# A change to a kernel

A Trainium2 kernel in raw Bass. Each change is traced through the code before it is run; then its result is given, and at the end why.

## The inputs

From the reference program:

~~~python
D_MODEL = 1024
BATCH = 1
SEQ = 512
DEPTH = 2
HEAD_DIM = 64
GROUP_HEADS = 4
GROUP_WIDTH = GROUP_HEADS * HEAD_DIM
N_GROUPS = 4
D_MIX = N_GROUPS * GROUP_WIDTH
NSA_HEADS = GROUP_HEADS
GDN_HEADS = GROUP_HEADS
MLSTM_HEADS = GROUP_HEADS
CMP_STRIDE = 16
CMP_BLOCK = 2 * CMP_STRIDE
CMP_HIDDEN = 256
SLC_BLOCK = 64
N_SLC = 16
N_LOCAL_SLC = 2
WINDOW = 512
Q_BLOCK = 128
FORCE = 1e6
N_BUCKETS = 32
MAX_DISTANCE = 128
SC_WIDTH = 3
GDN_CONV = 4
GDN_CHUNK = 64
MLSTM_CHUNK = 64
D_FF = 2816
N_SUBLAYERS = 3
EPS = 1e-6
D_IN = sum(s for _, s in IN_LAYOUT)
D_MIX_2 = D_MODEL
D_SGU = D_MIX_2 // 2
SGU_GROUPS = 4
SGU_GROUP_DIM = D_SGU // SGU_GROUPS
CHUNK = 128
D_ATTN = D_MIX_2 - D_SGU
N_HEADS = 4
HEAD_DIM_2 = D_ATTN // N_HEADS // 2
V_HEAD_DIM = 2 * HEAD_DIM_2
ROT_DIM = HEAD_DIM_2 // 4
ROPE_THETA = 500000.0
CONV_WIDTH = 3
D_IN_2 = 2 * D_SGU + 3 * D_ATTN
_first_inputs = second_inputs
_narrow_inputs = second_inputs
_drawn_inputs = setup_inputs
def setup_inputs(seed=0):
    out = dict(first_inputs(seed))
    for name, value in second_inputs(seed + 1).items():
        if name != "x":
            out[name + "_2"] = value
    return out
def setup_inputs(seed=0):
    import zlib
    import numpy as np
    out = dict(_drawn_inputs(seed))
    spreads = {}
    factors = {'q_norm_g': 8.0,
     'k_norm_g': 8.0,
     'gdn_norm_g': 8.0,
     'mlstm_norm_g': 8.0,
     'mix_norm_g': 2.828,
     'lambda_q1_2': 4.917,
     'lambda_k1_2': 3.483}
    for name, (base, spread) in spreads.items():
        noise = np.random.default_rng([zlib.crc32(name.encode()), seed]).standard_normal(out[name].shape)
        drawn = base * np.exp(spread * noise) if base else spread * noise
        out[name] = jnp.asarray(drawn.astype(out[name].dtype))
    for name, factor in factors.items():
        out[name] = (out[name] * factor).astype(out[name].dtype)
    return out
~~~

## The kernel

This version passes the check below. Parts that the changes do not touch are left out, as marked.

~~~python
from contextlib import ExitStack
import numpy as np
import concourse.bass as bass
from concourse import mybir
F32 = mybir.dt.float32
F32R = mybir.dt.float32r
I32 = mybir.dt.int32
ALU = mybir.AluOpType
ACT = mybir.ActivationFunctionType
AX = mybir.AxisListType
P = 128
T = 512
TT = T // P
D = 1024
KT = D // P
L = 2
FF = 2816
FT = FF // P
KH = FT // 2
EPS = 1e-6
NMOD = 9 * KT
N_NEXT = 3 * KT
ADA1 = 5 * KT // 2
ADA2 = 4 * KT // 2
U_UP1 = 0
# ... lines 26 to 33 left out
C_NORM = 0
C_ADAB = C_NORM + 3 * KT
# ... lines 36 to 46 left out
C_POS = C_SMA + 1
C_END1 = C_POS + 16
# ... lines 49 to 71 left out
H = 4
HD = 64
NB = 32
# ... lines 75 to 91 left out
    at = {}
# ... lines 93 to 161 left out
    at = {}
# ... lines 163 to 187 left out
X_ID, X_ONE, X_BO, X_CM, X_CMT, X_SA, X_CS, X_SG, X_EPS = 0, P, 2 * P, 3 * P, 4 * P, 5 * P, 5 * P + 4, 5 * P + 32, 5 * P + 33
# ... lines 189 to 194 left out
X_END = X_I2 + 32
WARM = 4
# ... lines 197 to 202 stand in the diff
    "h_hi": 24, "h_lo": 24, "mixc_in0": 16, "mixc_in1": 16, "mixc_in2": 16, "mixc_in3": 16, "pm": 30, "cv": 24,
# ... lines 204 to 314 left out
def build(nc, a, out):
    ctx = ExitStack()
    with ctx:
# ... lines 318 to 320 left out
        def place(name, shape, dt=F32, at=None):
            size = 4 * int(np.prod(shape[1:]))
            if at is None:
                at = top[0]
                top[0] += (size + 31) // 32 * 32
            return nc.alloc_sbuf_tensor_at(name, shape, dt, offset=at)
        TB = 4 * T
        o_h = base + KT * TB
        o_g = o_h + 2 * KT * TB
        xT = place("xT", [P, KT, T])
# ... lines 331 to 342 left out
        sumsq = place("sumsq", [P, T])
        sqt = place("sqt", [P, T])
        rstd = place("rstd", [P, T])
        xn = place("xn", [P, 2, T])
        hf = place("hf", [P, 2, T])
# ... lines 348 to 350 left out
        cst = place("cst", [P, X_END])
        pars = [place(f"par{i}", [P, max(C_END1, E_END)]) for i in range(2)]
        par = pars[0]
        mod = place("mod", [P, NMOD + N_NEXT])
        modA = place("modA", [P, 3 * KT])
# ... lines 356 to 359 left out
        bm = place("bm", [P, H, T])
        o_cst_end["cb"] = top[0]
        cb = place("cb", [P, TT, H, 32])
        tab = place("tab", [NB + 1, H])
        assert top[0] <= nc.sbuf_usable_end - 64, top[0] - nc.sbuf_usable_end
# ... lines 365 to 383 stand in the diff
        w2v = pmv("w2v", 33.25, [P, 2, HD])
# ... lines 385 to 478 left out
        ident = cst[:, X_ID:X_ID + P]
        ones = cst[:, X_ONE:X_ONE + P]
# ... lines 481 to 487 left out
        bank = [ctx.enter_context(nc.psum_tensor(f"bank{i}", [P, 512], F32)) for i in range(8)]
        def col(c, n=1):
            return par[:, c:c + n]
        def bc(ap, shape):
            return ap.broadcast_to(shape)
        S = Names()
        layer_sems = []
        names = {}
        def sem(name, layered=True):
            s = ctx.enter_context(nc.semaphore(name))
            if layered:
                layer_sems.append(s)
                names[s.num] = name
            return s
        S.const_in = sem("const_in", False)
        S.x_in = sem("x_in", False)
        S.x_turned = sem("x_turned", False)
        S.x_copied = sem("x_copied", False)
        S.tab_in = sem("tab_in", False)
        S.tab_set = sem("tab_set", False)
        S.bias_ps = sem("bias_ps", False)
        S.bias_sb = sem("bias_sb", False)
        S.bias_out = sem("bias_out", False)
        S.skew_in = sem("skew_in", False)
        S.bm_ps = sem("bm_ps", False)
        S.bm_set = sem("bm_set", False)
        S.cb_set = sem("cb_set", False)
        S.fin = sem("fin", False)
        S.stored0 = sem("stored0", False)
        S.stored1 = sem("stored1", False)
        S.pos_in = sem("pos_in", False)
        S.trig_v = sem("trig_v", False)
        S.trig_a = sem("trig_a", False)
        S.flat = sem("flat", False)
        S.t_hi = sem("t_hi", False)
        S.t_lo = sem("t_lo", False)
        S.cond = sem("cond", False)
# ... lines 525 to 530 stand in the diff
        S.w_hi = sem("w_hi")
        S.w_lo = sem("w_lo")
        S.w_used = sem("w_used")
        S.sil = sem("sil")
        S.g_mul = sem("g_mul")
        S.g_hi = sem("g_hi")
        S.g_lo = sem("g_lo")
        S.x_new = sem("x_new")
        S.x_half = sem("x_half")
        S.par_in = sem("par_in", False)
        S.ada_in0 = sem("ada_in0")
        S.ada_in1 = sem("ada_in1")
        S.ada_in2 = sem("ada_in2")
        S.ada_in3 = sem("ada_in3")
        S.ada_sum = sem("ada_sum")
        S.ada_done = sem("ada_done")
        S.mod_set = sem("mod_set")
        S.pool = sem("pool")
        S.sumsq = sem("sumsq")
        S.ms = sem("ms")
        S.ln = sem("ln")
        S.rstd = sem("rstd")
        S.last_sq = sem("last_sq")
        S.hf_a = sem("hf_a")
        S.hf = sem("hf")
        S.h_hi_a = sem("h_hi_a")
        S.h_hi = sem("h_hi")
        S.h_lo = sem("h_lo")
        S.mixc_in0 = sem("mixc_in0")
        S.mixc_in1 = sem("mixc_in1")
        S.mixc_in2 = sem("mixc_in2")
        S.mixc_in3 = sem("mixc_in3")
        S.pm = sem("pm")
        S.cv = sem("cv")
        S.conv_silu = sem("conv_silu")
        S.g_sig = sem("g_sig")
        S.sm_v = sem("sm_v")
        S.sm_a = sem("sm_a")
        S.ar_ps = sem("ar_ps")
        S.colp = sem("colp")
        S.b_pool = sem("b_pool")
        S.b_cv = sem("b_cv")
        S.b_ss = sem("b_ss")
        S.b_rs = sem("b_rs")
        S.n_sq = sem("n_sq")
        S.n_ss = sem("n_ss")
        S.n_rs = sem("n_rs")
        S.n_out = sem("n_out")
        S.d_nmp = sem("d_nmp")
        S.d_nm = sem("d_nm")
        S.d_vt = sem("d_vt")
        S.d_vd = sem("d_vd")
        S.d_one = sem("d_one")
        S.d_s = sem("d_s")
        S.d_wd = sem("d_wd")
        S.d_wt = sem("d_wt")
        S.d_nd = sem("d_nd")
        S.d_post = sem("d_post")
        S.d_sv = sem("d_sv")
        S.o_sq = sem("o_sq")
        S.o_v = sem("o_v")
        S.o_rs = sem("o_rs")
        S.o_t = sem("o_t")
        S.c_kt = sem("c_kt")
        S.c_v1 = sem("c_v1")
        S.c_vt = sem("c_vt")
        S.c_a = sem("c_a")
        S.c_bp = sem("c_bp")
        S.c_gp = sem("c_gp")
        S.c_grp = sem("c_grp")
        S.c_v2 = sem("c_v2")
        S.c_kk = sem("c_kk")
        S.c_kq = sem("c_kq")
        S.c_qd = sem("c_qd")
        S.c_xt = sem("c_xt")
        S.c_nk = sem("c_nk")
        S.c_z = sem("c_z")
        S.c_zc = sem("c_zc")
        S.c_xz = sem("c_xz")
        S.c_xu = sem("c_xu")
        S.c_zp = sem("c_zp")
        S.c_pu = sem("c_pu")
        S.c_u = sem("c_u")
        S.c_uc = sem("c_uc")
        S.c_w = sem("c_w")
        S.c_wc = sem("c_wc")
        S.c_wp = sem("c_wp")
        S.c_vn = sem("c_vn")
        S.c_o = sem("c_o")
        S.c_od = sem("c_od")
        S.c_sp = sem("c_sp")
        S.c_st = sem("c_st")
        S.a_x2 = sem("a_x2")
        S.a_x2h = sem("a_x2h")
        S.a_x2l = sem("a_x2l")
        S.a_v = sem("a_v")
        S.a_hid = sem("a_hid")
        S.a_v6 = sem("a_v6")
        S.a_yc = sem("a_yc")
        S.a_he = sem("a_he")
        S.a_kc = sem("a_kc")
        S.a_kcs = sem("a_kcs")
        S.a_kcr = sem("a_kcr")
        S.a_vt = sem("a_vt")
        S.a_cl = sem("a_cl")
        S.a_cv = sem("a_cv")
        S.a_ce = sem("a_ce")
        S.a_ct = sem("a_ct")
        S.a_ctc = sem("a_ctc")
        S.a_co = sem("a_co")
        S.a_s = sem("a_s")
        S.a_l = sem("a_l")
        S.a_nm = sem("a_nm")
        S.a_e = sem("a_e")
        S.a_t = sem("a_t")
        S.a_tc = sem("a_tc")
        S.a_pv = sem("a_pv")
        S.a_yv = sem("a_yv")
        S.y_hi = sem("y_hi")
        S.y_lo = sem("y_lo")
        S.w_in = [S.w_in0, S.w_in1]
        S.ws_in = S.ada_in0
        S.bs_in = S.ada_in1
        S.ws_set = S.b_pool
        S.lam_v = S.b_cv
        S.lam_ps = S.b_ss
        S.lam_e = S.b_rs
        S.gelu = S.conv_silu
        S.rot_ps = S.c_kt
        S.rot_cos = S.c_qd
        S.rot_sin = S.c_v1
        S.rot_x = S.c_v2
        S.va_t = S.d_vt
        S.va_sb = S.d_vd
        S.vg_t = S.c_vt
        S.vg_sb = S.c_a
        S.mixed = S.c_u
        S.mix_b = S.c_uc
        S.mix_y = S.c_w
        S.s_ps = S.a_s
        S.s_max = S.a_l
        S.s_neg = S.a_nm
        S.s_exp = S.a_e
        S.s_small = S.a_v
        S.s_diff = S.a_cv
        S.s_t = S.a_t
        S.s_tsb = S.a_tc
        S.s_val = S.a_pv
        S.s_y = S.a_yv
# ... lines 680 to 686 stand in the diff
        base = {}
        def begin(l):
            nonlocal par
            par = pars[l % 2]
            for s in layer_sems:
                base[s.num] = min(l, L) * FIRST_COUNTS.get(names[s.num], 0) + max(l - L, 0) * SECOND_COUNTS.get(names[s.num], 0)
        def at(s, n):
            return base[s.num] + n
        block = ctx.enter_context(nc.Block())
# ... lines 696 to 721 stand in the diff
                sp.dma_start(wR[n][:, 0:tiles, :], src).then_inc(S.w_in[n], 16)
# ... lines 723 to 726 left out
            def stream(ubase, count, w, l, tiles, third=False):
# ... lines 728 to 731 left out
                with sp.Fori(2 if third else 0, count // 2) as i:
                    for n in range(2):
                        unit(ubase + 2 * i + n, w[l, 2 * i + n], tiles, n)
            def stream_ada(ubase, w, aw, l, norm, turns, done):
                def tiles(t, parity, wait=True):
                    if wait:
                        sp.wait_ge(S.ada_done, at(S.ada_done, done + t - 1))
# ... lines 739 to 765 stand in the diff
                    for i in range(2):
                        unit(U_IN + 2 * n + i, a["w_mix"][l, 2 * n + i], KT, i)
# ... lines 768 to 808 left out
        def _(act):
            def hi(u, count, tiles, n, first=False):
                act.wait_ge(S.w_in[n], at(S.w_in[n], 16 * count))
                if not first:
                    act.wait_ge(S.w_used, at(S.w_used, u - 1))
                act.activation(wH[n][:, 0:tiles, :], wR[n][:, 0:tiles, :], ACT.Copy).then_inc(S.w_hi, 1)
            def hi_third(u):
                act.wait_ge(S.w_in[0], at(S.w_in[0], 16 * (u // 2 + 1)))
                act.activation(third[0][:, :, :], wR[0][:, 0:KT, :], ACT.Copy).then_inc(S.w_hi, 1)
            def seam_third(u):
                log_exp()
                act.wait_ge(S.w_in[0], at(S.w_in[0], 16 * (u // 2 + 1)))
# ... lines 821 to 827 stand in the diff
                    act.wait_ge(S.w_used, at(S.w_used, ubase + 2 * i + 1))
                    if later(at(S.g_mul, gbase + i)):
                        act.wait_ge(S.g_mul, at(S.g_mul, gbase + i))
                    act.activation(sil[:, :], bank[0][:, :], ACT.Silu).then_inc(S.sil, 1)
# ... lines 832 to 837 stand in the diff
            def plain(ubase, pairs, tiles, next_tiles, ahead=0, between=None):
                if ahead:
                    hi_ahead(ubase, 0, 1, tiles)
                with act.Fori(ahead, pairs - 1) as i:
# ... lines 842 to 856 left out
            def last_norm(n):
                for e, c in enumerate(HALVES):
                    act.wait_ge(S.ms, at(S.ms, 2 * n + e + 1))
                    inverse_root(rstd[:, c], bank[MS_BANK[e]][:, 0:W2], 1.0 / D, eps, S.rstd)
            def norm(n, sub, start=False):
                last_norm(n)
                for e, c in enumerate(HALVES):
                    if e:
                        act.wait_ge(S.hf, at(S.hf, KT * n + 1))
                    else:
                        act.wait_ge(S.hf_a, at(S.hf_a, n + 1))
                    act.activation(hH[:, 0, c], hf[:, 0, c], ACT.Identity,
                                   bias=mod[:, 3 * sub * KT:3 * sub * KT + 1]).then_inc(S.h_hi if e else S.h_hi_a, 1)
                for k in range(1, KT):
# ... lines 871 to 879 stand in the diff
            def inverse_root(dst, src, scale, bias, out):
# ... lines 881 to 989 left out
            def mix_c():
# ... lines 991 to 1020 left out
                for t in range(TT):
                    act.wait_ge(S.c_o, at(S.c_o, t + 1))
                    act.activation(OD[:, t, :], bank[5 + t % 2][:, 0:H * HD], ACT.Copy).then_inc(S.c_od, 1)
# ... lines 1024 to 1027 left out
            def mix_out():
# ... lines 1029 to 1031 left out
                for k, tile in enumerate(Y_TILES):
# ... lines 1033 to 1048 stand in the diff
                norm(1, 1)
# ... lines 1050 to 1137 left out
            def up2(ubase, next_tiles):
# ... lines 1139 to 1142 left out
                def turn(i, tiles):
                    if later(i):
                        hi_ahead(ubase, i, 0, tiles)
                    act.wait_ge(S.w_used, at(S.w_used, ubase + 2 * i + 1))
                    act.wait_ge(S.g_mul, at(S.g_mul, i))
                    last_tap(i, 0)
                    act.wait_ge(S.f_conv, at(S.f_conv, 4 * i + 2))
                    act.activation(sil[:, :], xn[:, 0, :], ACT.Silu).then_inc(S.sil, 1)
                    act.wait_ge(S.w_used, at(S.w_used, ubase + 2 * i + 2))
                    last_tap(i, 1)
                    hi_ahead(ubase, i, 1, tiles)
# ... lines 1154 to 1177 left out
            last_norm(0)
# ... lines 1179 to 1215 stand in the diff
                                  ALU.subtract).then_inc(S.w_lo, 1)
            def lo(u, tiles, n):
# ... lines 1218 to 1224 stand in the diff
                        dve.wait_ge(S.ada_in[s], at(S.ada_in[s], 8 * (done + i - parity) + 16))
                        dots(adaw[s][:, :], acc[:, parity, j:j + 1]).then_inc(S.ada_sum, 1)
                    dve.wait_ge(S.ada_sum, at(S.ada_sum, 2 * (done + i) + 2))
                    dve.tensor_copy(mod[:, bass.ds(N_NEXT + 2 * (done + i), 2)], acc[:, parity, :]).then_inc(S.ada_done, 1)
                def turn(i, tiles):
                    if later(i):
                        lo(ubase + 2 * i + 2, tiles, 0)
                    dve.wait_ge(S.sil, at(S.sil, gbase + i + 1))
                    dve.wait_ge(S.w_used, at(S.w_used, ubase + 2 * i + 2))
                    dve.tensor_tensor(gf[:, :], bank[1][:, :], sil[:, :], ALU.mult).then_inc(S.g_mul, 1)
                    dve.wait_ge(S.g_mul, at(S.g_mul, gbase + i + 1))
                    dve.tensor_copy(gH[:, i, :], gf[:, :]).then_inc(S.g_hi, 1)
                    dve.wait_ge(S.g_hi, at(S.g_hi, gbase + i + 1))
                    dve.tensor_tensor(gL[:, i, :], gf[:, :], gH[:, i, :].bitcast(F32), ALU.subtract).then_inc(S.g_lo, 1)
                    lo(ubase + 2 * i + 3, tiles, 1)
# ... lines 1240 to 1246 stand in the diff
                dve.wait_ge(S.ada_done, at(S.ada_done, done + turns))
                with dve.Fori(turns, FT - 1) as i:
                    turn(i, KT)
                turn(FT - 1, next_tiles)
            def add_to_x(m, b, sub):
                dve.scalar_tensor_tensor(xT[:, m, :], bank[b][:, :], gate[:, bass.ds(sub * KT + m, 1)],
                                         xT[:, m, :], ALU.mult, ALU.add).then_inc(S.x_new, 1)
            def add_last(b, sub):
                for e, c in enumerate(HALVES):
                    dve.scalar_tensor_tensor(xT[:, KT - 1, c], bank[b][:, c], gate[:, sub * KT + KT - 1:sub * KT + KT],
                                             xT[:, KT - 1, c], ALU.mult, ALU.add).then_inc(S.x_new if e else S.x_half, 1)
# ... lines 1258 to 1287 left out
            def project_in(ubase, count, bcol, next_tiles):
                def turn(i, tiles):
                    for n in range(2):
                        if n or later(i):
                            lo(ubase + 2 * i + n + 2, tiles, n)
                        dve.wait_ge(S.w_used, at(S.w_used, ubase + 2 * i + n + 1))
                        if bcol is None:
                            dve.tensor_copy(pm[:, 2 * i + n, :], bank[n][:, :]).then_inc(S.pm, 1)
                        else:
                            dve.tensor_scalar(pm[:, 2 * i + n, :], bank[n][:, :], par[:, bass.ds(bcol + 2 * i + n, 1)], None,
                                              ALU.add).then_inc(S.pm, 1)
# ... lines 1299 to 1302 left out
            def project_out(ubase, sub, next_tiles, ahead=None):
                def turn(i):
                    for n in range(2):
                        if n or later(i):
                            lo(ubase + 2 * i + n + 2, KT, n)
                        dve.wait_ge(S.w_used, at(S.w_used, ubase + 2 * i + n + 1))
                        add_to_x(2 * i + n, n, sub)
# ... lines 1310 to 1320 left out
            def norm(n, sub, start=False):
# ... lines 1322 to 1334 left out
                low(0, HALVES[1]).then_inc(S.h_lo, 1)
                for k in range(1, KT + 1):
                    if k < KT:
                        if k >= 2:
                            dve.wait_ge(S.h_lo, at(S.h_lo, KT * n + k - 1))
                        high(k)
# ... lines 1341 to 1349 stand in the diff
                if d == 0:
                    dve.tensor_scalar(dst, src, col(wcol + taps - 1), None, ALU.mult).then_inc(sem, 1)
# ... lines 1352 to 1405 left out
            def compressed_keys():
                dve.wait_ge(S.a_kcr, at(S.a_kcr, 1))
                for e in range(2):
                    r = slice(e * HD, (e + 1) * HD)
# ... lines 1410 to 1415 stand in the diff
                dve.wait_ge(S.a_cv, at(S.a_cv, 1))
# ... lines 1417 to 1508 left out
            def logits_a(n, h):
# ... lines 1510 to 1515 stand in the diff
                    dve.wait_ge(S.a_s, at(S.a_s, 4 * n + h + 1))
                    dve.tensor_tensor_reduce(LL[b][:, h, 0:w], bank[2 + h % 2][:, 0:w], bm[:, h, 384 - P * i:384 - P * i + w],
# ... lines 1518 to 1636 left out
            def mix_c():
# ... lines 1638 to 1729 left out
                for j in range(2):
                    y = pm[:, PB_B + j, :]
                    dve.scalar_tensor_tensor(y, y, col(C_MIXB + j), bank[2][:, :], ALU.mult, ALU.mult).then_inc(S.n_out, 1)
# ... lines 1733 to 1740 left out
            def scaled(s, done):
                dve.scalar_tensor_tensor(modA[:, s * KT:(s + 1) * KT], mod[:, (3 * s + 1) * KT:(3 * s + 2) * KT], 1.0,
                                         col(C_NORM + s * KT, KT), ALU.add, ALU.mult).then_inc(S.mod_set, 1)
# ... lines 1744 to 1749 stand in the diff
            def prepare1(l):
                begin(l)
                dve.wait_ge(S.par_in, 16 * (l + 1))
                dve.tensor_tensor(mod[:, 0:N_NEXT], mod[:, NMOD:NMOD + N_NEXT], col(C_ADAB, N_NEXT), ALU.add).then_inc(S.mod_set, 1)
                dve.wait_ge(S.mod_set, at(S.mod_set, 1))
                scaled(0, 1)
            def prepare2(l):
                begin(L + l)
                dve.wait_ge(S.par_in, 16 * (L + l + 1))
                dve.tensor_copy(modA[:, 0:2 * KT], par[:, E_NORM:E_NORM + 2 * KT]).then_inc(S.mod_set, 1)
                if l == 0:
                    dve.memset(mod[:, 0:4 * KT], 0.0)
                    dve.memset(gate[:, 0:2 * KT], 1.0).then_inc(S.flat, 1)
                    dve.wait_ge(S.flat, 1)
# ... lines 1764 to 1772 stand in the diff
                norm(1, 1)
# ... lines 1774 to 1780 left out
                dve.tensor_tensor(mod[:, c], mod[:, c], par[:, C_ADAB + 8 * KT:C_ADAB + NMOD], ALU.add).then_inc(S.mod_set, 1)
                dve.wait_ge(S.mod_set, at(S.mod_set, 8))
# ... lines 1783 to 1947 left out
            def up2(ubase, next_tiles):
# ... lines 1949 to 1955 left out
                def turn(i, tiles):
                    if later(i):
                        lo(ubase + 2 * i + 2, tiles, 0)
                    taps(i, 0)
                    taps(i, 1)
                    dve.wait_ge(S.sil, at(S.sil, i + 1))
                    dve.tensor_tensor(gf[:, :], xn[:, 1, :], sil[:, :], ALU.mult).then_inc(S.g_mul, 1)
                    lo(ubase + 2 * i + 3, tiles, 1)
                    dve.wait_ge(S.g_mul, at(S.g_mul, i + 1))
                    dve.tensor_copy(gH[:, i, :], gf[:, :]).then_inc(S.g_hi, 1)
                    dve.wait_ge(S.g_hi, at(S.g_hi, i + 1))
                    dve.tensor_tensor(gL[:, i, :], gf[:, :], gH[:, i, :].bitcast(F32), ALU.subtract).then_inc(S.g_lo, 1)
# ... lines 1968 to 1987 left out
            for k in range(KT):
                dve.scalar_tensor_tensor(xT[:, k, :], xT[:, k, :], e_fin[:, k:k + 1], rstd[:, :], ALU.mult,
                                         ALU.mult).then_inc(S.x_new, 1)
            for t in range(TT):
                for k in range(KT):
                    n = t * KT + k
                    dve.wait_ge(S.x_turned, KT + n + 1)
# ... lines 1995 to 2006 stand in the diff
                        pool.wait_ge(S.pool, at(S.pool, c + 2 * m))
                        pool.tensor_tensor(sumsq[:, :], sumsq[:, :], rstd[:, :], ALU.add).then_inc(S.pool, 1)
                        pool.wait_ge(S.pool, at(S.pool, c + 2 * m + 1))
                pool.sem_inc(S.sumsq, 1)
# ... lines 2011 to 2048 left out
            def mix_c():
# ... lines 2050 to 2062 left out
                pool.wait_ge(S.c_a, at(S.c_a, n_c_seg(TT * H)))
# ... lines 2064 to 2073 stand in the diff
                mix_c()
                head_out(2, S.c_od, TT)
                square_sum(KT, 2)
# ... lines 2077 to 2109 left out
        def _(pe):
            pe.wait_ge(S.const_in, 32)
            pe.wait_ge(S.x_in, 16)
            for k in range(KT):
                for t in range(TT):
                    mm = pe.transpose(bank[k][:, t * P:(t + 1) * P], xin[:, t, k * P:(k + 1) * P], ident)
                mm.then_inc(S.x_turned, 1)
            pe.wait_ge(S.tab_in, 64)
            pe.wait_ge(S.x_copied, KT)
            pe.matmul(bank[0][0:H, :], tab[:, :], OHR[:, 0:512], start=True, stop=True)
            pe.matmul(bank[1][0:H, 0:P], tab[:, :], OHR[:, 512:640], start=True, stop=True)
# ... lines 2121 to 2132 stand in the diff
                        pe.wait_ge(ready[0], at(ready[0], ready[1] + k + 1))
# ... lines 2134 to 2138 left out
            def first_two(u, ready):
                pe.wait_ge(S.w_lo, at(S.w_lo, u + 2))
                for k in range(KT):
                    pe.wait_ge(ready[0], at(ready[0], ready[1] + k + 1))
# ... lines 2143 to 2148 left out
            def products_third(o):
                for k in range(KT):
                    pe.matmul(o, third[0][:, k, :], hH[:, k, :], start=k == 0, stop=False)
# ... lines 2152 to 2158 stand in the diff
                    if third:
                        products_third(bank[0][:, :])
                    else:
                        products(bank[0][:, :], 0, KT, hH, hL, 0, True, True)
                    pe.wait_ge(S.w_lo, at(S.w_lo, ubase + 2 * i + 2))
                    pe.wait_ge(S.g_mul, at(S.g_mul, gbase + i))
# ... lines 2165 to 2170 stand in the diff
            def down(ubase, xbase, gdone):
                def tile(m, b):
                    for n in range(2):
                        pe.wait_ge(S.w_lo, at(S.w_lo, ubase + 2 * m + n + 1))
                        if isinstance(m, int) and m == 0:
                            pe.wait_ge(S.g_lo, at(S.g_lo, gdone - (0 if n else KH)))
                        if n == 0 and later(at(S.x_new, xbase + m - 1)):
                            pe.wait_ge(S.x_new, at(S.x_new, xbase + m - 1))
# ... lines 2179 to 2184 left out
            def project(ubase, pairs, out_sem, obase, ready):
                def turn(i, third=False):
                    for n in range(2):
                        pe.wait_ge(S.w_lo, at(S.w_lo, ubase + 2 * i + n + 1))
                        pe.wait_ge(out_sem, at(out_sem, obase + 2 * i + n - 1))
                        if third and n == 0:
                            products_third(bank[n][:, :])
                        else:
                            products(bank[n][:, :], n, KT, hH, hL, 0, True, True)
                first_two(ubase, ready)
                turn(1, True)
# ... lines 2196 to 2201 stand in the diff
            def mean_square(n, seam=True):
                pe.wait_ge(S.sumsq, at(S.sumsq, n + 1))
                for e, c in enumerate(HALVES):
                    pe.matmul(bank[MS_BANK[e]][:, 0:W2], ones, sumsq[:, c], start=True, stop=False)
                for e, c in enumerate(HALVES):
                    pe.wait_ge(S.last_sq, at(S.last_sq, 2 * n + e + 1))
# ... lines 2208 to 2215 stand in the diff
                    pe.matmul(o, wL[n][:, k, :], hH[:, k, :], start=False, stop=False)
# ... lines 2217 to 2489 left out
            def mix_c_scan():
# ... lines 2491 to 2508 left out
                for t in range(TT):
# ... lines 2510 to 2530 left out
                    if t == 0:
                        head_out(1, YA, 0)
                        for j in range(2):
                            pe.wait_ge(S.b_pool, at(S.b_pool, n_b_sq(j + 1)))
                            mm = pe.matmul(bank[2][:, :], ones, pm[:, PB_C + j, :], start=j == 0, stop=j == 1)
# ... lines 2536 to 2544 stand in the diff
                mix_c_scan()
                project(U_OUT, KT // 2, S.x_new, KT, (S.y_lo, 0))
                mean_square(2)
                up(U_UP2, FT, (S.h_lo, 2 * KT))
# ... lines 2549 to 2650 left out
            def up2(ubase, ready):
                def turn(i, third=False):
                    for half in range(2):
                        pe.wait_ge(S.w_lo, at(S.w_lo, ubase + 2 * i + half + 1))
                        pe.wait_ge(S.f_conv, at(S.f_conv, 4 * i - 2 + 2 * half))
                        if third and half == 0:
                            products_third(bank[half][:, :])
                        else:
                            products(bank[half][:, :], half, KT, hH, hL, 0, True, True)
# ... lines 2660 to 2749 left out
def layout(inputs):
# ... lines 2751 to 2772 left out
    first = ada[:, 0:N_NEXT]
# ... lines 2774 to 2813 left out
~~~

## The check

Each version is built for the chip and then run in the instruction-level simulator with its race detector on. The run must end, and the outputs must be finite and agree with the reference within bounds. A version can fail by a data race, a semaphore race, a deadlock, NaN or inf, wrong values, a read of memory that it has not written, or a refusal by the build. The simulator fills memory that was never written with NaN and refuses most reads of bytes that still belong to an earlier tile.

## Change 1, to the kernel above

~~~diff
--- before.py
+++ after.py
@@ -197,6 +197,7 @@
 W2 = T // 2
 HALVES = (slice(0, W2), slice(W2, T))
 MS_BANK = (6, 5)
+ADA_PARTS = ((0, 4), (4, 8), (8, 14), (14, 16))
 FIRST_COUNTS = {"w_in0": 1328, "w_in1": 1328, "w_hi": 166, "w_lo": 166, "w_used": 166, "sil": 44, "g_mul": 44, "g_hi": 44,
     "g_lo": 44, "x_new": 24, "ada_in0": 288, "ada_in1": 288, "ada_in2": 288, "ada_in3": 288, "ada_sum": 72,
     "ada_done": 36, "mod_set": 9, "pool": 39, "sumsq": 3, "ms": 6, "ln": 19, "rstd": 6, "last_sq": 6, "hf": 24,
@@ -365,19 +366,21 @@
         pm = place("pm", [P, 2 * FT, T], at=o_g)
         ht = place("ht", [P, 2 * KT, T], at=o_h)
         xin = place("xin", [P, TT, D], at=o_g + 13 * TB)
-        ada0 = [place(f"ada0{j}", [P, KT, D], at=at) for j, at in enumerate((o_g + 28 * TB, o_h, o_g + 28 * TB))]
+        ada0 = [place(f"ada0{j}", [P, KT, D], at=at) for j, at in enumerate((o_g + 28 * TB, o_h))]
+        adag = [place("adag0", [P, KT - 1, D], at=o_g + 28 * TB), place("adag1", [P, 1, D], at=o_g + 10 * TB)]
         adaw = [place(f"adaw{j}", [P, D], at=at)
                 for j, at in enumerate((o_misc - 4 * TB, o_misc - 2 * TB, o_g + 20 * TB, o_g + 42 * TB))]
         def pmv(name, tile, shape, dt=F32):
             return place(name, shape, dt, at=o_g + int(tile * TB))
         def htv(name, tile, shape, dt=F32):
             return place(name, shape, dt, at=o_h + int(tile * TB))
-        OHR = pmv("ohr", 0, [NB + 1, 640])
-        OHF = pmv("ohf", 2, [NB + 1, 1056])
-        FLIP = pmv("flip", 5, [P, P])
-        SKEW = pmv("skew", 6, [P, H, T])
-        CROW = pmv("crow", 10, [H, 1056])
-        CSKEW = pmv("cskew", 21, [P, H, 896])
+        OHR = pmv("ohr", 5, [NB + 1, 640])
+        OHF = pmv("ohf", 6.25, [NB + 1, 1056])
+        FLIP = pmv("flip", 9, [P, P])
+        SKEW = pmv("skew", 5, [P, H, T])
+        BROW = pmv("brow", 9.25, [H, 640])
+        CROW = pmv("crow", 10.5, [H, 1056])
+        CSKEW = pmv("cskew", 13, [P, H, 896])
         LM = pmv("LM", 30, [P, 7, P])
         RS = pmv("RS", 31.75, [P, T])
         w2k = pmv("w2k", 32.75, [P, 2, P])
@@ -525,6 +528,10 @@
         S.ada0_in0 = sem("ada0_in0", False)
         S.ada0_in1 = sem("ada0_in1", False)
         S.ada0_in2 = sem("ada0_in2", False)
+        S.ada0_in3 = sem("ada0_in3", False)
+        S.gate_in = sem("gate_in", False)
+        S.sq0 = sem("sq0", False)
+        S.sq0_used = sem("sq0_used", False)
         S.ada0_done = sem("ada0_done", False)
         S.w_in0 = sem("w_in0")
         S.w_in1 = sem("w_in1")
@@ -680,7 +687,7 @@
         S.f_tap = S.c_z
         S.f_conv = S.c_xu
         S.ada_in = [S.ada_in0, S.ada_in1, S.ada_in2, S.ada_in3]
-        S.ada0_in = [S.ada0_in0, S.ada0_in1, S.ada0_in2]
+        S.ada0_in = [S.ada0_in0, S.ada0_in1, S.ada0_in2, S.ada0_in3]
         S.stored = [S.stored0, S.stored1]
         bias_dram = nc.dram_tensor("bias_by_distance", (H, 640), F32, kind="Internal").ap()
         cbias_dram = nc.dram_tensor("bias_by_distance_up", (H, 1056), F32, kind="Internal").ap()
@@ -696,26 +703,19 @@
         @block.sync
         def _(sp):
             sp.dma_start(cst[:, :], a["cst"]).then_inc(S.const_in, 16)
+            sp.dma_start(xin[:, :, :], a["x"].rearrange("(t p) d -> p t d", p=P)).then_inc(S.x_in, 16)
             sp.dma_start(cond[:, :], bc(a["c"], [P, D])).then_inc(S.const_in, 16)
-            sp.dma_start(xin[:, :, :], a["x"].rearrange("(t p) d -> p t d", p=P)).then_inc(S.x_in, 16)
             sp.wait_ge(S.tab_set, 1)
             sp.dma_start(tab[0:NB, :], a["t5_table"]).then_inc(S.tab_in, 16)
             sp.dma_start(OHR[:, :], a["c_ohr"]).then_inc(S.tab_in, 16)
             sp.dma_start(OHF[:, :], a["c_ohf"]).then_inc(S.tab_in, 16)
             sp.dma_start(FLIP[:, :], a["c_flip"]).then_inc(S.tab_in, 16)
-            sp.dma_start(ada0[0][:, :, :], a["ada_first"][:, 0:KT]).then_inc(S.ada0_in[0], 16)
-            sp.wait_ge(S.bias_sb, 1)
-            sp.dma_start(bias_dram, hf[0:H, :, :].rearrange("p a b -> p (a b)")[:, 0:640]).then_inc(S.bias_out, 16)
-            sp.dma_start(cbias_dram, CROW[:, :]).then_inc(S.bias_out, 16)
-            sp.wait_ge(S.bias_out, 32)
-            sp.dma_start(SKEW[:, :, :], bass.AP(bias_dram.tensor, 0, [[1, P], [640, H], [1, T]])).then_inc(S.skew_in, 16)
-            sp.dma_start(CSKEW[:, :, :], bass.AP(cbias_dram.tensor, 0, [[1, P], [1056, H], [1, 896]])).then_inc(S.skew_in, 16)
-            sp.dma_start(ada0[1][:, :, :], a["ada_first"][:, KT:2 * KT]).then_inc(S.ada0_in[1], 16)
-            sp.wait_ge(S.ada0_done, 1)
-            sp.dma_start(ada0[2][:, :, :], a["ada_first"][:, 2 * KT:3 * KT]).then_inc(S.ada0_in[2], 16)
-            sp.wait_ge(S.bm_set, H)
-            sp.wait_ge(S.cb_set, 1)
-            sp.wait_ge(S.x_turned, KT)
+            def ada_part(c):
+                t0, t1 = ADA_PARTS[c]
+                j = t0 // KT
+                sp.dma_start(ada0[j][:, t0 - j * KT:t1 - j * KT, :], a["ada_first"][:, t0:t1]).then_inc(S.ada0_in[c], 16)
+            for c in range(3):
+                ada_part(c)
             def unit(u, src, tiles, n, first=False):
                 if not first:
                     sp.wait_ge(S.w_lo, at(S.w_lo, u - 1))
@@ -739,27 +739,42 @@
                     for j in range(2):
                         s = 2 * parity + j
                         sp.dma_start(adaw[s][:, :], aw[l, 2 * t + j]).then_inc(S.ada_in[s], 16)
+                start = ubase == 0 and l == 0
                 for n in range(2):
-                    unit(ubase + n, w[l, n], KT, n, ubase == 0 and l == 0)
+                    unit(ubase + n, w[l, n], KT, n, start)
+                if start:
+                    sp.dma_start(par[:, 0:C_END1], a["par1"][l]).then_inc(S.par_in, 16)
+                    ada_part(3)
+                    sp.wait_ge(S.bias_sb, 1)
+                    sp.dma_start(bias_dram, BROW[:, :]).then_inc(S.bias_out, 16)
+                    sp.dma_start(cbias_dram, CROW[:, :]).then_inc(S.bias_out, 16)
                 def turn(t, parity, ada):
                     for n in range(2):
                         unit(ubase + 2 * t + n, w[l, 2 * t + n], KT, n)
                     if ada:
                         tiles(t, parity)
                 turn(1, 1, False)
+                if start:
+                    sp.wait_ge(S.bias_out, 32)
+                    sp.wait_ge(S.x_turned, KT)
+                    sp.dma_start(SKEW[:, :, :], bass.AP(bias_dram.tensor, 0, [[1, P], [640, H], [1, T]])).then_inc(S.skew_in, 16)
+                    sp.dma_start(CSKEW[:, :, :], bass.AP(cbias_dram.tensor, 0, [[1, P], [1056, H], [1, 896]])).then_inc(S.skew_in, 16)
                 sp.wait_ge(S.h_lo, at(S.h_lo, KT * (norm + 1)))
                 if ubase or l:
                     third_split()
                 tiles(0, 0, False)
                 tiles(1, 1, False)
-                with sp.Fori(1, turns // 2) as i:
+                if start:
+                    turn(2, 0, True)
+                    sp.dma_start(adag[0][:, :, :], a["ada_first"][:, 2 * KT:3 * KT - 1]).then_inc(S.gate_in, 16)
+                    sp.dma_start(adag[1][:, :, :], a["ada_first"][:, 3 * KT - 1:3 * KT]).then_inc(S.gate_in, 16)
+                    turn(3, 1, True)
+                with sp.Fori(2 if start else 1, turns // 2) as i:
                     for e in range(2):
                         turn(2 * i + e, e, True)
                 with sp.Fori(turns, FT) as i:
                     turn(i, 0, False)
             def layer1(l):
-                if l == 0:
-                    sp.dma_start(par[:, 0:C_END1], a["par1"][l]).then_inc(S.par_in, 16)
                 stream_ada(U_UP1, a["ffn1_w13"], a["ada_w1"], l, 0, ADA1, 0)
                 stream(U_DN1, 2 * KT, a["ffn1_w2"], l, KH)
                 for n in range(2):
@@ -821,7 +836,7 @@
                 act.activation(third[0][:, :, :], wR[0][:, 0:KT, :], ACT.Copy).then_inc(S.t_hi, 1)
             def hi_ahead(ubase, i, n, tiles):
                 hi(ubase + 2 * i + n + 2, ubase // 2 + i + 2, tiles, n)
-            def up(ubase, gbase, next_tiles):
+            def up(ubase, gbase, next_tiles, between=None):
                 def turn(i, tiles):
                     if later(i):
                         hi_ahead(ubase, i, 0, tiles)
@@ -832,6 +847,8 @@
                     hi_ahead(ubase, i, 1, tiles)
                 act.preload_act_table(ACT.Silu)
                 turn(0, KT)
+                if between:
+                    between()
                 with act.Fori(1, FT - 1) as i:
                     turn(i, KT)
                 turn(FT - 1, next_tiles)
@@ -871,9 +888,6 @@
                     act.wait_ge(S.hf, at(S.hf, KT * n + k + 1))
                     act.activation(hH[:, k, :], hf[:, k % 2, :], ACT.Identity,
                                    bias=mod[:, 3 * sub * KT + k:3 * sub * KT + k + 1]).then_inc(S.h_hi, 1)
-                    if start and k == 2:
-                        for b in range(2):
-                            hi(b, 1, KT, b, True)
                 if start:
                     hi_third(2)
             logs = [0]
@@ -1033,16 +1047,39 @@
                     act.activation(hH[:, k, :], pm[:, tile, :], ACT.Copy).then_inc(S.y_hi, 1)
             act.wait_ge(S.const_in, 32)
             act.activation(cond[:, :], cond[:, :], ACT.Silu).then_inc(S.cond, 1)
-            act.wait_ge(S.x_copied, KT)
-            act.activation(sqt[:, :], xT[:, KT - 1, :], ACT.Square).then_inc(S.last_sq, 2)
+            for k in range(KT):
+                act.wait_ge(S.x_turned, k + 1)
+                act.activation(xT[:, k, :], bank[k][:, :], ACT.Copy).then_inc(S.x_copied, 1)
+            for k in range(KT):
+                if k >= 2:
+                    act.wait_ge(S.sq0_used, k - 1)
+                act.wait_ge(S.x_copied, k + 1)
+                mm = act.activation((sumsq, sqt)[k % 2][:, :], xT[:, k, :], ACT.Square)
+                if k < KT - 1:
+                    mm.then_inc(S.sq0, 1)
+                else:
+                    mm.then_inc(S.last_sq, 2)
+            act.wait_ge(S.bias_ps, 1)
+            act.activation(BROW[:, 0:512], bank[0][0:H, :], ACT.Copy)
+            act.activation(BROW[:, 512:640], bank[1][0:H, 0:P], ACT.Copy)
+            for b, c, w in ((2, 0, 512), (3, 512, 512), (4, 1024, 32)):
+                mm = act.activation(CROW[:, c:c + w], bank[b][0:H, 0:w], ACT.Copy)
+            mm.then_inc(S.bias_sb, 1)
             log_exp()
+            begin(0)
+            for b in range(2):
+                hi(b, 1, KT, b, True)
+            def bias_tables():
+                for h in range(H):
+                    act.wait_ge(S.bm_ps, h + 1)
+                    act.activation(bm[:, h, :], bank[4 + h][:, :], ACT.Copy).then_inc(S.bm_set, 1)
             def layer1(l):
                 logs[0] = 0
                 if l:
                     seam_third(2)
                     last_square(0, 0)
                 norm(0, 0, l == 0)
-                up(U_UP1, 0, KH)
+                up(U_UP1, 0, KH, None if l else bias_tables)
                 plain(U_DN1, KT, KH, KT)
                 seam_third(U_IN + 2)
                 last_square(1, KT)
@@ -1179,37 +1216,18 @@
         @block.vector
         def _(dve):
             dve.memset(tab[:, :], MASKED).then_inc(S.tab_set, 1)
-            for k in range(KT):
-                dve.wait_ge(S.x_turned, k + 1)
-                dve.tensor_copy(xT[:, k, :], bank[k][:, :]).then_inc(S.x_copied, 1)
             def dots(w, dst):
                 return dve.tensor_tensor_reduce(w, w, cond[:, :], 1.0, 0.0, ALU.mult, ALU.add, dst)
             dve.wait_ge(S.cond, 1)
-            def first(j):
-                dve.wait_ge(S.ada0_in[j], 16)
-                for t in range(KT):
-                    mm = dots(ada0[j][:, t, :], mod[:, NMOD + j * KT + t:NMOD + j * KT + t + 1])
+            def first(c):
+                dve.wait_ge(S.ada0_in[c], 16)
+                for t in range(*ADA_PARTS[c]):
+                    mm = dots(ada0[t // KT][:, t % KT, :], mod[:, NMOD + t:NMOD + t + 1])
                 mm.then_inc(S.ada0_done, 1)
-            dve.wait_ge(S.bias_ps, 1)
-            brow = hf[0:H, :, :].rearrange("p a b -> p (a b)")
-            dve.tensor_copy(brow[:, 0:512], bank[0][0:H, :])
-            dve.tensor_copy(brow[:, 512:640], bank[1][0:H, 0:P])
-            for b, c, w in ((2, 0, 512), (3, 512, 512), (4, 1024, 32)):
-                mm = dve.tensor_copy(CROW[:, c:c + w], bank[b][0:H, 0:w])
-            mm.then_inc(S.bias_sb, 1)
-            first(0)
-            dve.wait_ge(S.skew_in, 32)
-            sk = CSKEW[:, :, :].rearrange("p h (c s) -> p c h s", s=16)
-            for n in range(32):
-                c = 31 - n
-                mm = dve.tensor_copy(cb[:, :, :, n], sk[:, c:c + 8 * TT - 7:8, :, 0])
-            mm.then_inc(S.cb_set, 1)
-            for h in range(H):
-                dve.wait_ge(S.bm_ps, h + 1)
-                dve.tensor_copy(bm[:, h, :], bank[4 + h][:, :]).then_inc(S.bm_set, 1)
-            first(1)
-            first(2)
-            dve.wait_ge(S.ada0_done, 3)
+            def first_gate(t):
+                mm = dots((adag[0][:, t, :] if t < KT - 1 else adag[1][:, 0, :]), mod[:, NMOD + 2 * KT + t:NMOD + 2 * KT + t + 1])
+                if t == KT - 1:
+                    mm.then_inc(S.ada0_done, 1)
             def lo_third(u):
                 dve.wait_ge(S.w_hi, at(S.w_hi, u + 1))
                 dve.tensor_tensor(third[1][:, :, :], wR[0][:, 0:KT, :], third[0][:, :, :].bitcast(F32),
@@ -1218,7 +1236,7 @@
                 dve.wait_ge(S.w_hi, at(S.w_hi, u + 1))
                 dve.tensor_tensor(wL[n][:, 0:tiles, :], wR[n][:, 0:tiles, :], wH[n][:, 0:tiles, :].bitcast(F32),
                                   ALU.subtract).then_inc(S.w_lo, 1)
-            def up(ubase, gbase, next_tiles, turns, done):
+            def up(ubase, gbase, next_tiles, turns, done, start=False):
                 def columns(i, parity):
                     for j in range(2):
                         s = 2 * parity + j
@@ -1240,7 +1258,22 @@
                 for e in range(2):
                     turn(e, KT)
                     columns(e, e)
-                with dve.Fori(1, turns // 2) as i:
+                if start:
+                    dve.wait_ge(S.gate_in, 32)
+                    for e in range(4):
+                        turn(2 + e, KT)
+                        columns(2 + e, e % 2)
+                        first_gate(2 * e)
+                        first_gate(2 * e + 1)
+                    dve.wait_ge(S.ada0_done, 5)
+                    c = slice(2 * KT, 3 * KT)
+                    dve.tensor_tensor(mod[:, c], mod[:, NMOD + 2 * KT:NMOD + 3 * KT], par[:, C_ADAB + 2 * KT:C_ADAB + 3 * KT],
+                                      ALU.add).then_inc(S.ada0_done, 1)
+                    dve.wait_ge(S.ada0_done, 6)
+                    set_gate(0)
+                    dve.wait_ge(S.mod_set, at(S.mod_set, 3))
+                    dve.wait_ge(S.cb_set, 1)
+                with dve.Fori(3 if start else 1, turns // 2) as i:
                     for e in range(2):
                         turn(2 * i + e, KT)
                         columns(2 * i + e, e)
@@ -1341,9 +1374,6 @@
                     if k > 1:
                         dve.wait_ge(S.h_hi, at(S.h_hi, KT * n + k))
                         low(k - 1).then_inc(S.h_lo, 1)
-                    if start and k == 2:
-                        for b in range(2):
-                            lo(b, KT, b)
                 if start:
                     lo_third(2)
             def conv(dst, src, wcol, taps, sem, n, d):
@@ -1410,6 +1440,7 @@
                     mm = dve.scalar_tensor_tensor(KCB[r, e, :], KCF[r, :], par[r, C_KG:C_KG + 1], KCQ[r, :], ALU.mult, ALU.mult)
                 mm.then_inc(S.a_v, 1)
             def compressed_max():
+                dve.wait_ge(S.cb_set, 1)
                 dve.wait_ge(S.a_cl, at(S.a_cl, 1))
                 dve.tensor_tensor(LC[:, :, :, :], bank[5][:, :].rearrange("p (t h n) -> p t h n", t=TT, h=H), cb[:, :, :, :],
                                   ALU.add).then_inc(S.a_cv, 1)
@@ -1510,6 +1541,8 @@
                 i, b = n // 2, n % 2
                 if n < 2 * TT:
                     w = (i + 1) * P
+                    if n == 0 and h == 0:
+                        dve.wait_ge(S.bm_set, H)
                     if n >= 2 and h == 0:
                         dve.wait_ge(S.a_t, at(S.a_t, 4 * (n - 1)))
                         dve.wait_ge(S.a_e, at(S.a_e, 4 * (n - 1)))
@@ -1744,6 +1777,20 @@
                 if s < 2:
                     set_gate(s)
                 dve.wait_ge(S.mod_set, at(S.mod_set, done + (2 if s < 2 else 1)))
+            def prepare_start():
+                begin(0)
+                for c in range(3):
+                    first(c)
+                for b in range(2):
+                    lo(b, KT, b)
+                dve.wait_ge(S.par_in, 16)
+                first(3)
+                dve.wait_ge(S.ada0_done, 4)
+                dve.tensor_tensor(mod[:, 0:2 * KT], mod[:, NMOD:NMOD + 2 * KT], col(C_ADAB, 2 * KT), ALU.add).then_inc(S.mod_set, 1)
+                dve.wait_ge(S.mod_set, at(S.mod_set, 1))
+                dve.scalar_tensor_tensor(modA[:, 0:KT], mod[:, KT:2 * KT], 1.0, col(C_NORM, KT), ALU.add,
+                                         ALU.mult).then_inc(S.mod_set, 1)
+                dve.wait_ge(S.mod_set, at(S.mod_set, 2))
             def set_gate(s):
                 dve.tensor_scalar(gate[:, s * KT:(s + 1) * KT], mod[:, (3 * s + 2) * KT:(3 * s + 3) * KT],
                                   1.0 if s == 1 else 0.5, None, ALU.mult).then_inc(S.mod_set, 1)
@@ -1764,9 +1811,9 @@
                 dve.wait_ge(S.mod_set, at(S.mod_set, 1))
             def layer1(l):
                 if l == 0:
-                    prepare1(0)
+                    prepare_start()
                 norm(0, 0, l == 0)
-                up(U_UP1, 0, KH, ADA1, 0)
+                up(U_UP1, 0, KH, ADA1, 0, l == 0)
                 c = slice(N_NEXT, 8 * KT)
                 dve.tensor_tensor(mod[:, c], mod[:, c], par[:, C_ADAB + N_NEXT:C_ADAB + 8 * KT], ALU.add).then_inc(S.mod_set, 1)
                 down(U_DN1, 0, KT, lambda: scaled(1, 4))
@@ -1995,12 +2042,10 @@
                     dve.tensor_copy(xin[:, t, k * P:(k + 1) * P], bank[n % 4][:, 0:P]).then_inc(S.fin, 1)
         @block.gpsimd
         def _(pool):
-            pool.wait_ge(S.x_copied, KT)
             def square_sum(xbase, n):
                 c = (2 * KT - 3) * n
                 for m in range(KT - 1):
-                    if xbase is not None:
-                        pool.wait_ge(S.x_new, at(S.x_new, xbase + m + 1))
+                    pool.wait_ge(S.x_new, at(S.x_new, xbase + m + 1))
                     dst = rstd if m else sumsq
                     pool.tensor_tensor(dst[:, :], xT[:, m, :], xT[:, m, :], ALU.mult).then_inc(S.pool, 1)
                     if m:
@@ -2064,10 +2109,21 @@
                 pool.wait_ge(S.c_v2, at(S.c_v2, n_c_nn(H)))
                 for k in range(1, 7):
                     level(k)
+            def compressed_bias():
+                pool.wait_ge(S.skew_in, 32)
+                sk = CSKEW[:, :, :].rearrange("p h (c s) -> p c h s", s=16)
+                for n in range(32):
+                    c = 31 - n
+                    mm = pool.tensor_copy(cb[:, :, :, n], sk[:, c:c + 8 * TT - 7:8, :, 0])
+                mm.then_inc(S.cb_set, 1)
             def layer1(l):
-                square_sum(-KT if l else None, 0)
                 if l:
+                    square_sum(-KT, 0)
                     lo_third()
+                else:
+                    pool.sem_inc(S.pool, 2 * KT - 3)
+                    pool.sem_inc(S.sumsq, 1)
+                    compressed_bias()
                 square_sum(0, 1)
                 lo_third()
                 mixers_in()
@@ -2121,12 +2177,22 @@
             for b, c, w in ((2, 0, 512), (3, 512, 512), (4, 1024, 32)):
                 mm = pe.matmul(bank[b][0:H, 0:w], tab[:, :], OHF[:, c:c + w], start=True, stop=True)
             mm.then_inc(S.bias_ps, 1)
-            pe.wait_ge(S.skew_in, 32)
-            pe.wait_ge(S.bias_sb, 1)
-            for h in range(H):
-                pe.matmul(bank[4 + h][:, :], FLIP[:, :], SKEW[:, h, :], start=True, stop=True).then_inc(S.bm_ps, 1)
-            pe.wait_ge(S.bm_set, H)
-            pe.wait_ge(S.cb_set, 1)
+            buf = (sumsq, sqt)
+            for k in range(KT):
+                if k < KT - 1:
+                    pe.wait_ge(S.sq0, k + 1)
+                else:
+                    pe.wait_ge(S.last_sq, 2)
+                for e, c in enumerate(HALVES):
+                    mm = pe.matmul(bank[MS_BANK[e]][:, 0:W2], ones, buf[k % 2][:, c], start=k == 0, stop=k == KT - 1)
+                    if k == KT - 1:
+                        mm.then_inc(S.ms, 1)
+                if k < KT - 1:
+                    mm.then_inc(S.sq0_used, 1)
+            def bias_tables():
+                pe.wait_ge(S.skew_in, 32)
+                for h in range(H):
+                    pe.matmul(bank[4 + h][:, :], FLIP[:, :], SKEW[:, h, :], start=True, stop=True).then_inc(S.bm_ps, 1)
             def products(o, n, tiles, rH, rL, k0, start, stop, ready=None):
                 for k in range(tiles):
                     if ready:
@@ -2152,7 +2218,7 @@
                     pe.matmul(o, third[1][:, k, :], hH[:, k, :], start=False, stop=False)
                     mm = pe.matmul(o, third[0][:, k, :], hL[:, k, :], start=False, stop=k == KT - 1)
                 mm.then_inc(S.w_used, 1)
-            def up(ubase, gbase, ready):
+            def up(ubase, gbase, ready, between=None):
                 def turn(i, third=False):
                     pe.wait_ge(S.w_lo, at(S.w_lo, ubase + 2 * i + 1))
                     pe.wait_ge(S.sil, at(S.sil, gbase + i))
@@ -2165,6 +2231,8 @@
                     products(bank[1][:, :], 1, KT, hH, hL, 0, True, True)
                 first_two(ubase, ready)
                 third_ready()
+                if between:
+                    between()
                 turn(1, True)
                 with pe.Fori(2, FT) as i:
                     turn(i)
@@ -2196,6 +2264,9 @@
                 with pe.Fori(2, pairs) as i:
                     turn(i)
             thirds = [0]
+            def warm(count):
+                for _ in range(count):
+                    pe.matmul(bank[7][:, 0:2 * P], ident, cst[:, 0:2 * P], start=True, stop=True)
             def third_ready():
                 if thirds[0]:
                     pe.wait_ge(S.t_lo, thirds[0])
@@ -2208,8 +2279,7 @@
                     pe.matmul(bank[MS_BANK[e]][:, 0:W2], ones, sqt[:, c], start=False, stop=True).then_inc(S.ms, 1)
                 if seam:
                     thirds[0] += 1
-                    for _ in range(WARM):
-                        pe.matmul(bank[7][:, 0:2 * P], ident, cst[:, 0:2 * P], start=True, stop=True)
+                    warm(WARM)
             def quarter(o, n, q):
                 for k in range(2 * q, 2 * q + 2):
                     pe.matmul(o, wH[n][:, k, :], hH[:, k, :], start=k == 0, stop=False)
@@ -2536,9 +2606,15 @@
                         mm.then_inc(S.b_ss, 1)
                 head_out(2)
             def layer1(l):
-                mean_square(0, l > 0)
-                up(U_UP1, 0, (S.h_lo, 0))
+                if l:
+                    mean_square(0)
+                else:
+                    pe.wait_ge(S.mod_set, at(S.mod_set, 2))
+                    warm(3)
+                up(U_UP1, 0, (S.h_lo, 0), None if l else bias_tables)
                 down(U_DN1, 0, FT)
+                if l == 0:
+                    pe.wait_ge(S.bm_set, H)
                 mean_square(1)
                 mixers_in((S.h_lo, KT))
                 mix_c()
~~~

### Trace

1. Hunks in order.
- `ADA_PARTS` is new.
- Layout: `ada0` loses its third buffer, `adag` is added, `OHR/OHF/FLIP/SKEW/CROW/CSKEW` move, `BROW` is new.
- Four semaphores are added: `ada0_in3`, `gate_in`, `sq0`, `sq0_used`.
- SP prologue: x is loaded earlier, ada comes in parts, and the bias round trip moves into `stream_ada`. The waits on `bm_set` and `cb_set` leave SP.
- ACT: copies x out of PSUM, squares it, evacuates the bias rows, runs `hi(0)` and `hi(1)` early, copies `bm` in `bias_tables`.
- DVE: loses those copies, gains `prepare_start`, `first_gate`, a split `up`, and waits on `cb_set` and `bm_set`.
- Pool: builds `cb` and signals `pool` and `sumsq` by `sem_inc`.
- PE: accumulates mean squares in banks 6 and 5, writes FLIP products to banks 4..7 inside `up`, adds `warm`.

2. Layout in tiles of TB = 2048 bytes from o_g. OHR is 2560 B: 5..6.25. OHF is 4224 B: 6.25..8.3125. FLIP: 9..9.25. SKEW is 8192 B: 5..9. BROW: 9.25..10.5. CROW: 10.5..12.5625. CSKEW is 14336 B: 13..20. xin: 13..21. adag1: 10..12. adaw[2]: 20..22. ada0[0]: 28..44. adag0 has 7 rows of 4096 B: 28..42. adaw[3]: 42..44. The overlaps needing order are SKEW on OHR/OHF, CSKEW on xin, adag1 on BROW/CROW, adag0 and adaw[3] on ada0[0], and adaw[2] on xin.

3. Is SKEW loaded too early? SP waits `bias_out` 32 first. That needs `bias_sb`, which ACT raises after `bias_ps`, which is on the last OHF matmul. Matmuls complete in program order, so OHR and OHF have been read. CSKEW waits `x_turned` KT, the last transpose of xin. Both DRAM rows have landed at 32, since two DMAs give 16 each. The farthest reads are element 127+511 = 638 of 640 and 127+895 = 1022 of 1056. These overlaps are ordered.

4. adag0 replaces ada0[0]. SP issues it after `S.h_lo` at KT; DVE raises h_lo only in norm, after `first(0)`, `first(1)` and the wait `ada0_done` 4. adaw[3] has the same wait. adag1 covers BROW/CROW, whose DMA reads ended at `bias_out` 32. ada0[1] lies at o_h, where the norm buffers appear to lie; ACT writes hH after `hf_a`, raised by DVE after all dots on ada0[1]. Ordered.

5. Could the gated products overwrite live prologue data? Taking gH from o_g and gL 22 tiles on (their lines are left out), turn i writes tiles i and 22+i. Turn 5 hits SKEW: but `between()` on PE precedes `turn(1, True)`, and DVE turn 1 already needs PE's w_used 4, so all FLIP matmuls are done. Turn 6 hits adag0 at 28: DVE first does `first_gate(0..7)` in turns 2..5 and waits `ada0_done` 5. Turn 10 hits adag1, later still. Turn 13 hits CSKEW, read by Pool: `dve.wait_ge(S.cb_set, 1)` stands before the loop from turn 6. That line closes this cross-engine hazard, which Pool created. Tiles 20, 21, 42, 43 are reached after the 20 column turns.

6. The ACT square pipeline. Buffers alternate sumsq, sqt. k=2 waits sq0_used 1 (k=0 consumed); k=5 waits 4 (k=3 consumed); k=7 waits 6 (k=5 consumed). PE waits sq0 k+1 for k 0..6, then last_sq 2 for k=7. Each read of xT follows its own `x_copied` wait. The mean goes to banks 6 and 5, start at k=0 and stop at k=7, separate banks, so neither group clears the other. ms ends at 2, matching last_norm's 1 and 2. Banks 5 and 6 held x, and PE waited `x_copied` KT before.

7. PSUM collisions. Bias rows occupy banks 0..4; ACT reads them while PE writes only 5 and 6. PE next touches bank 0 in `first_two`, after w_lo 2, which follows `hi(0)`, `hi(1)`, issued on ACT after the bias copies; ScalarE is strict FIFO. FLIP products go to 4..7 after the first products, whose h_lo needs the rstd that ACT drew from 5 and 6. ACT copies bank 4+h after `bm_ps` h+1. `warm(3)` in bank 7 precedes them on the same engine. The next bank 5..7 writer in `mean_square(1)` waits `bm_set` H. down's banks are left out, but ACT copies bm before its turn 1, so down is later anyway. No bank conflict is seen.

8. Deadlock trial. SP: ada parts, units 0 and 1, par, part 3, wait bias_sb. ACT gets there from const_in, x and tab DMAs, all issued earlier. unit 2 waits w_lo 1, unit 3 waits w_lo 2: DVE gives these after parts 0..2 and ACT's hi. SP issues SKEW before waiting h_lo, so PE's skew_in wait does not hold a cycle. h_lo needs norm, which needs ms and par_in, both supplied. Then units 4 and 5 need w_lo 3 and 4 (lo_third, DVE turn 0), and `tiles(2, 0)` needs ada_done 1 from `columns(0, 0)`. DVE reaches `gate_in` after turn 1, which needs units 4 and 5, issued before that tiles wait. Next, units 6 and 7 need w_lo 5 and 6, given by turn 1 before the gate wait. ACT stops in bias_tables only for PE matmuls. It moves.

9. Counts. SP turns: 1, 2, 3, then Fori from 2 pairs to 10 gives 4..19; DVE: 0, 1, 2..5, then 6..19. `columns(5, 1)` waits 8·4+16 = 48, the third load of that slot. mod_set: two in prepare_start, third in set_gate, fourth before `scaled(1, 4)`. pool: sem_inc 13 equals (2·8−3), so 39 per layer stays; sumsq 3 stays. w_hi and w_lo keep order 0, 1, 2. ada0_done reaches 4, 5, 6. gate_in is waited at the full 32.

10. Bases and values. ACT calls `begin(0)` before `hi`; `prepare_start` calls it before `lo`. mod columns 0..15 and modA 0..7 are set before norm; shift columns 0..7 are what ACT reads, so the late write of 16..23 is disjoint. Gate 0 is ready before down. `columns` writes from column 24 to 63 in this up, below NMOD = 72, so the first-layer dots survive. The ada parts map 0..3, 4..7, 8..13, 14..15 to the same 16 columns.

11. Operands and moved readers. Pool copies only SBUF to SBUF, which is legal; the inc is on the last of 32 copies, and each core takes its queue in order. cb is read in `compressed_max` after `cb_set`; bm in `logits_a` after `bm_set` H. xT, now written by ACT, is read by DVE in norm, presumably after rstd from the same ACT; those lines are left out. About 160 semaphores are declared, below the 256 on the core, of which some are reserved.

12. Weighing: no fault followed to an end. The riskiest access is DVE writing gH over CSKEW while Pool reads it; `dve.wait_ge(S.cb_set, 1)` before the loop closes it. Remaining doubt lies in unseen buffer addresses. The forecast is a pass.

Verdict before the run: it passes the check (chance of passing: 83 in 100).

### Result

The version passed the check. It also gave the right result on a Trainium2 chip.

## Why change 1 passed

A near version deadlocked:

~~~text
DeadlockException: Deadlock detected!
simulate(): machine quiescent with 43 timeline(s) still parked — deadlock:
  core 0 I-1308: parked on SemWait { wait: SyncWait { sync_type: semaphore, id: 131, ant_name: Some("w_in0"), wait_mode: sem_ge_imm, wait_value: Some(3376), wait_reg: None }, receive_overhead_ns: 8 }
  core 0 I-240: parked on SemWait { wait: SyncWait { sync_type: semaphore, id: 134, ant_name: Some("w_lo"), wait_mode: sem_ge_imm, wait_value: Some(1), wait_reg: None }, receive_overhead_ns: 0 }
[cut]
~~~

From that version to this one:

~~~diff
--- before.py
+++ after.py
@@ -1067,4 +1067,5 @@
             mm.then_inc(S.bias_sb, 1)
             log_exp()
+            begin(0)
             for b in range(2):
                 hi(b, 1, KT, b, True)
~~~

The most fragile move is `hi(b, 1, KT, b, True)` from inside ACT's norm into ACT's prologue. `hi` waits on `at(S.w_in[n], 16 * count)`, and `at` adds `base[s.num]`. That dictionary is ordinary Python state shared by all engine blocks and set only by `begin(l)`. The sync block is written before the ACT block, so ACT inherits whatever base SP's last layer left.

The near version lacked `begin(0)`, and its message shows this: w_in0 waited for 3376. That is 16 plus a base of 3360, and 3360 = 2·1328 + 704. The 1328 is printed in `FIRST_COUNTS`. The 704 would be the second-kind layers' share; its table is not printed. Only the first load of 16 could arrive, so ACT likely parked there.

The parked wait for w_lo at 1 is likely SP's `unit(2)`, which waits `at(S.w_lo, u - 1)`. DVE cannot raise w_lo before ACT's w_hi.

With `begin(0)` the base is 0 and the wait is 16. In the earlier kernel these two calls stood in `norm(0, 0, l == 0)`, called from `layer1`; the line setting the base there is left out. DVE's moved `lo` calls stand behind `begin(0)` in `prepare_start`. The deciding rule comes from the code and the message.

The trace in hindsight. The forecast was right. Step 10 decided it: "ACT calls `begin(0)` before `hi`" names the line the near version lacked, though without the stale base that omitting it leaves. Step 8 rests on that line.

One figure is off. Step 11 says "About 160 semaphores"; the printed declarations come to 153, and the version built with them.

Steps 4 and 5 guessed where hH, gH and gL lie. Step 7 left down's banks unseen, and step 11 assumed DVE reads xT after rstd and left wR unplaced. The simulator pass finds no fault in those orders on its schedule. The chip's right result is a separate run and does not prove every order.

To carry over. When waits with computed targets move out of a per-layer function into an engine's prologue, check what the build-time base holds at that point, including what an engine block written earlier left in it.
